# A change to a kernel

A Trainium2 kernel in raw Bass. Each change is traced through the code before it is run; then its result is given, and at the end why.

## The inputs

From the reference program:

~~~python
D_MODEL = 1024
BATCH = 1
SEQ = 256
DEPTH = 2
N_EVEN = (DEPTH + 1) // 2
N_ODD = DEPTH // 2
A_WIDTH = D_MODEL // 2
A_HEADS = 4
A_HEAD_DIM = A_WIDTH // A_HEADS
MLSTM_CHUNK = 128
CONV_WIDTH = 5
B_WIDTH = D_MODEL - A_WIDTH
B_GROUPS = 4
B_GROUP_DIM = B_WIDTH // B_GROUPS
SGU_CHUNK = 128
AB_IN = 4 * A_WIDTH + 4 * A_HEADS + 2 * B_WIDTH
C_HEADS = 16
C_NOPE = 64
C_ROPE = 32
C_V = 64
Q_LORA = 384
KV_LORA = 256
C_IN = Q_LORA + KV_LORA + C_ROPE
ROPE_BASE = 10000.0
Q_BLOCK = 128
D_FF = 4 * D_MODEL
EPS = 1e-6
DEPTH_2 = 1
N_HEADS = 16
HEAD_DIM = D_MODEL // N_HEADS
N_MIXERS = 2
CHUNK = 64
LEFT_CHUNKS = 8
BAND = (LEFT_CHUNKS + 1) * CHUNK
REL_CLIP = 128
N_REL = (CHUNK - 1) + REL_CLIP + 1
D_FF_2 = int(math.ceil(D_MODEL * 8 / 3 / 256) * 256)
N_A_LAYERS = (DEPTH_2 + N_MIXERS - 1) // N_MIXERS
RMS_EPS = 1e-6
_drawn_inputs = setup_inputs
def setup_inputs(seed=0):
    out = dict(first_inputs(seed))
    for name, value in second_inputs(seed + 1).items():
        if name != "x":
            out[name + "_2"] = value
    return out
def setup_inputs(seed=0):
    import zlib
    import numpy as np
    out = dict(_drawn_inputs(seed))
    spreads = {}
    factors = {'ab_norm': 2.903,
     'ab_head_g': 7.141,
     'ab_v_g': 7.022,
     'ab_bs': 7.614,
     'c_norm': 8.0,
     'c_q_g': 8.0,
     'c_kv_g': 8.0,
     'g_pre_mix_2': 3.263,
     'g_post_mix_2': 3.514,
     'g_pre_ffn_2': 3.67,
     'g_post_ffn_2': 4.847}
    for name, (base, spread) in spreads.items():
        noise = np.random.default_rng([zlib.crc32(name.encode()), seed]).standard_normal(out[name].shape)
        drawn = base * np.exp(spread * noise) if base else spread * noise
        out[name] = __import__('jax').numpy.asarray(drawn.astype(out[name].dtype))
    for name, factor in factors.items():
        out[name] = (out[name] * factor).astype(out[name].dtype)
    return out
~~~

## The kernel

This version passes the check below. Parts that the changes do not touch are left out, as marked.

~~~python
import math
from contextlib import ExitStack
import concourse.bass as bass
import numpy as np
from concourse import mybir
F32 = mybir.dt.float32
F32R = mybir.dt.float32r
I32 = mybir.dt.int32
ALU = mybir.AluOpType
ACT = mybir.ActivationFunctionType
AX = mybir.AxisListType
P = 128
D = 1024
KB = D // P
S = 256
TB = S // P
PIECE = 2048
# ... lines 18 to 22 left out
B_W, B_G = 512, 4
C_H, C_NOPE, C_ROPE, C_V = 16, 64, 32, 64
C_QK = C_NOPE + C_ROPE
HALF = C_ROPE // 2
# ... lines 27 to 39 left out
P_QK, P_VA, P_VB, P_U, P_OA, P_AOUT = 0, 4, 6, 8, 10, 12
# ... lines 41 to 44 left out
P_COUT = P_UKV + 2
# ... lines 46 to 49 left out
P_GLU = P_O2 + 4
PIECES = P_GLU + 3 * GC
QK_ORDER = (0, 2, 1, 3)
T_AB, T_AMIX, T_FFN0, T_C, T_LAT, T_CMIX, T_FFN1, T_2, T_2MIX, T_GLU = range(10)
# ... lines 54 to 62 left out
VEC = {"ab_norm": 0, "ab_head_g": 8, "ab_bs": 12, "c_norm": 16, "c_q_g": 24, "c_kv_g": 27,
# ... lines 64 to 80 left out
PAIRS = {t: (2, 3, 0, 1) if t == T_AMIX else tuple(range(T_BANKS[t])) for t in range(len(T_BANKS))}
# ... lines 82 to 87 left out
def build(nc, d, out):
    ctx = ExitStack()
    with ctx:
# ... lines 91 to 95 left out
        raw = sb("raw", [P, RING, PIECE])
        w_hi = sb("w_hi", [P, RING, PIECE], F32R)
        w_lo = sb("w_lo", [P, RING, PIECE], F32R)
# ... lines 99 to 101 left out
        h_hi, h_lo = h_both[:, :, 0, :], h_both[:, :, 1, :]
# ... lines 103 to 162 left out
        ws_raw = g_act[:, 2, :].rearrange("p (g t) -> p g t", g=B_G)
# ... lines 164 to 217 left out
        first_half = sem("first_half")
        arrived = [sem(f"arrived{i}") for i in range(RING)]
        hi_ready = sem("hi_ready")
        lo_ready = sem("lo_ready")
        hi_half = sem("hi_half")
        lo_half = sem("lo_half")
        piece_used = sem("piece_used")
        x_loaded = [sem(f"x_loaded{tb}") for tb in range(TB)]
        norm_loaded = sem("norm_loaded")
        vecs_loaded = sem("vecs_loaded")
        ws_loaded = sem("ws_loaded")
# ... lines 229 to 255 left out
        h_hi_ready = sem("h_hi_ready")
# ... lines 257 to 323 left out
        def rows_of(w, k0, k1):
            return w.rearrange("(k p) n -> p k n", p=P)[:, k0:k1, :]
        def cols_of(w, k0, k1, c0, c1):
            return w.rearrange("(k p) n -> p k n", p=P)[:, k0:k1, c0:c1]
        ab_w, c_w, qkv = d["ab_w_in"][0], d["c_w_in"][0], d["w_qkv_2"][0]
        SRC = {}
        for j in range(4):
            SRC[P_QK + j] = cols_of(ab_w, 0, KB, QK_ORDER[j] * CH, (QK_ORDER[j] + 1) * CH)
        for first, c0 in ((P_VA, 1024), (P_OA, 1536), (P_U, w_uv0), (P_VB, w_uv0 + B_W)):
            for j in range(2):
                half = 1 - j if first == P_OA else j
                SRC[first + j] = cols_of(ab_w, 4 * half, 4 * half + 4, c0, c0 + 512)
        for first, w in ((P_AOUT, d["ab_w_out"][0]), (P_COUT, d["c_w_out"][0]), (P_O2, d["w_o_2"][0])):
            for j in range(4):
                rows = PAIRS[T_AMIX][j] if first == P_AOUT else j
                SRC[first + j] = rows_of(w, 2 * rows, 2 * rows + 2)
        for j, (k0, k1) in enumerate(((0, 3), (3, 6), (6, 8))):
            SRC[P_CIN + j] = rows_of(c_w, k0, k1)
        for j in range(2):
            SRC[P_UKV + j] = cols_of(d["c_w_ukv"][0], 0, 2, j * 1024, (j + 1) * 1024)
        for j in range(3):
            SRC[P_UQ + j] = cols_of(d["c_w_uq"][0], 0, 3, j * 512, (j + 1) * 512)
        for j in range(8):
            c0 = (j % 2) * D + (j // 2) * CH
            SRC[P_QK2 + j] = cols_of(qkv, 0, KB, c0, c0 + CH)
        for n in range(2):
            for j in range(2):
                SRC[P_V2 + 2 * n + j] = cols_of(qkv, 4 * j, 4 * j + 4, 2 * D + n * 512, 2 * D + (n + 1) * 512)
        def width(n):
            if n in SRC:
                return SRC[n].shape[1] * SRC[n].shape[2]
            return PIECE
# ... lines 356 to 367 left out
        def t_base(t):
            return sum(T_BANKS[:t])
# ... lines 370 to 375 left out
        def bank(b, n=1):
            return psum[:, b:b + n, :].rearrange("p b c -> p (b c)")
# ... lines 378 to 383 left out
        def col(name, i):
            c = VEC[name] + i
            return cols[:, c:c + 1]
        def gain(t, k):
            if t == T_AB:
                return col("ab_norm", k)
# ... lines 390 to 404 left out
        def load_vec(engine, name):
            r0, v = VEC[name], d[name]
            if name == "ab_conv":
                v = v[0].rearrange("w (k p) -> (w k) p", p=P)
            elif name == "ab_bs":
                v = v[0]
            elif name == "final_norm":
                v = v.rearrange("(k p) -> k p", p=P)
            else:
                v = v.rearrange("l (k p) -> (l k) p", p=P)
            return engine.dma_start(vecs[r0:r0 + v.shape[0], :], v)
        block = ctx.enter_context(nc.Block())
        @block.sync
        def _(sp):
            def load(n, slot, src, wide=PIECE, a=None):
                if not (isinstance(n, int) and n < RING):
                    sp.wait_ge(lo_ready, n - RING + 1)
                dst = raw[:, slot, 0:wide].rearrange("p (a b) -> p a b", a=a)
                sp.dma_start(dst, src).then_inc(arrived[slot], 16)
            def load_static(n):
                load(n, n % RING, SRC[n], width(n), SRC[n].shape[1])
            def ffn(first, w1, w2):
# ... lines 427 to 429 left out
                with sp.Fori(0, (FC - 1) // 3) as i:
# ... lines 431 to 436 left out
            def glu(first):
# ... lines 438 to 440 left out
                load(first, first % RING, wg[:, :, 0:CH], a=KB)
                load(first + 1, (first + 1) % RING, wu[:, :, 0:CH], a=KB)
                with sp.Fori(0, GC - 1) as c:
                    n = first + 2
                    load(n + 3 * c, n % RING, wg[:, :, bass.ds((c + 1) * CH, CH)], a=KB)
                    load(n + 1 + 3 * c, (n + 1) % RING, wu[:, :, bass.ds((c + 1) * CH, CH)], a=KB)
                    load(n + 2 + 3 * c, (n + 2) % RING, wd[:, bass.ds(2 * c, 2), :], a=2)
# ... lines 448 to 469 stand in the diff
            sp.dma_start(pos_i[:, :], d["positions"][0].rearrange("(t p) -> p t", p=P),
                         allow_slow_non_contiguous=True).then_inc(pos_loaded, 16)
            sp.dma_start(rel_t[:, :], d["rel_bias_2"][0]).then_inc(rel_loaded, 16)
            for n in range(RING + 3, P_FFN0):
                load_static(n)
            ffn(P_FFN0, d["ffn_w1"][0], d["ffn_w2"][0])
            for n in range(P_CIN, P_FFN1):
# ... lines 477 to 482 left out
            for tb in range(TB):
                for half in range(2):
                    cs = slice(half * 512, (half + 1) * 512)
                    sp.wait_ge(x_ready, X_AT["out"] + 2 * tb + half + 1)
                    sp.dma_start(out_v[:, tb, cs], x[:, tb, cs]).then_inc(x_stored, 16)
            sp.wait_ge(x_stored, 16 * 2 * TB)
# ... lines 489 to 602 left out
        def _(act):
# ... lines 604 to 608 left out
            def hi(n):
                if n >= PIECES:
                    return
                act.wait_ge(arrived[n % RING], 16 * (n // RING + 1))
                if n >= RING:
                    act.wait_ge(piece_used, n - RING + 1)
                for dst, src in zip(views(n, w_hi, False), views(n, raw, True)):
                    ins = act.activation(dst, src, ACT.Copy)
                ins.then_inc(hi_ready, 1)
            def hi_quarter(n, c):
                if c == 0:
                    act.wait_ge(arrived[n % RING], 16 * (n // RING + 1))
                    act.wait_ge(piece_used, n - RING + 1)
                cs = slice(c * PIECE // 4, (c + 1) * PIECE // 4)
                ins = act.activation(w_hi[:, n % RING, cs], raw[:, n % RING, cs], ACT.Copy)
                if c == 3:
                    ins.then_inc(hi_ready, 1)
            def hi_loop(n0, i):
                slot = n0 % RING
                act.wait_ge(arrived[slot], 16 * (n0 // RING + 1) + 32 * i)
                act.wait_ge(piece_used, n0 - RING + 1 + 6 * i)
                act.activation(w_hi[:, slot, :], raw[:, slot, :], ACT.Copy).then_inc(hi_ready, 1)
            def turn(t, *part_of):
                part_of = part_of or (None,)
                for at, q in list(enumerate(PAIRS[t]))[slice(*part_of)]:
                    act.wait_ge(turned, turned_base(t) + at + 1)
                    if t == T_FFN0 and q == PAIRS[T_AMIX][3]:
                        act.wait_ge(piece_used, P_AOUT + 4)
                    for k in range(2 * q, min(2 * q + 2, T_BLOCKS[t])):
                        g = gain(t, k)
                        ins = act.activation(h_hi[:, k, :], bank(4 + q)[:, (k % 2) * S:(k % 2 + 1) * S], ACT.Copy,
                                             scale=1.0 if g is None else g)
                    ins.then_inc(h_hi_ready, 1)
            def mix_hi(t, q, pv, b):
                act.wait_ge(pv, 4 * q + 4)
                act.activation(mix_part(t, q, h_hi, g_hi), blocks(b), ACT.Copy).then_inc(h_hi_ready, 1)
# ... lines 645 to 655 left out
            def row_out(n, b):
                act.wait_ge(row_spread, n + 1)
                act.activation(r_row[:, :], bank(b)[:, 0:S], ACT.Copy).then_inc(row_ready, 1)
            def rs(name, i=0):
                c = JOBS[name][0] + i
                return rstd[:, c:c + 1]
            load_vec(act, "ab_norm").then_inc(norm_loaded, 16)
            act.dma_start(gw_raw[:, :, :], w_in[:, :, 4 * A_W:4 * A_W + 16]).then_inc(gw_loaded, 16)
# ... lines 664 to 683 stand in the diff
            act.activation(wsT[:, :, :], bank(1).rearrange("p (g t) -> p g t", g=B_G), ACT.Copy)
            act.activation(cols[:, KB:], bank(3)[:, KB:VECS], ACT.Copy).then_inc(cols_ready, 1)
            act.wait_ge(gate_abs, 1)
            step(act.activation(g_exp[0:ROWS, :], g_abs[0:ROWS, :], ACT.Exp, scale=-1.0))
            act.activation(g_ln[0:ROWS, :], g_exp[0:ROWS, :], ACT.Ln, bias=1.0).then_inc(gate_ln, 1)
            def silu(j):
                act.wait_ge(conv_done, j + 1)
                act.wait_ge(conv_pool, j + 1)
# ... lines 692 to 694 left out
            def conv_taps(j):
# ... lines 696 to 699 left out
                for t in range(TAPS):
                    dst = taps[:, j % 2, (t - 1) * S:t * S] if t else qk_conv[:, b, :]
                    ins = act.activation(dst, qk_pad[:, b, t:t + S], ACT.Copy, scale=col("ab_conv", 8 * t + b))
                ins.then_inc(taps_ready, 1)
            hi(P_QK + RING)
            for j in range(1, 4):
                hi(P_QK + j + RING)
                conv_taps(j - 1)
            act.wait_ge(rstd_ready, JOB_AT["ab1"] + 1)
            hi(P_VA + RING)
# ... lines 710 to 713 left out
            for tb in range(TB):
                act.activation(v_ext[:, tb, :, 0:A_D], bank(4 + tb).rearrange("p (h e) -> p h e", h=A_H), ACT.Copy,
                               scale=rs(f"ab{tb}"))\
                    .then_inc(evac_v, 1)
            hi(P_VA + 1 + RING)
            act.wait_ge(cols_turned, 1)
            tc = bank(6)[:, 0:4 * ROWS].rearrange("p (q t e) -> p q t e", q=2, t=TB)
            act.activation(a_col[:, :, :], tc[:, 0], ACT.Copy).then_inc(gcols_ready, 1)
# ... lines 722 to 733 left out
            hi(P_VB + RING)
# ... lines 735 to 738 left out
            hi(P_VB + 1 + RING)
# ... lines 740 to 743 left out
            hi(P_U + RING)
# ... lines 745 to 748 left out
            hi(P_U + 1 + RING)
            hi(P_OA + RING)
            turn(T_AMIX, 0, 2)
# ... lines 752 to 754 left out
            hi(P_OA + 1 + RING)
            hi(P_AOUT + RING)
            turn(T_AMIX, 2, 4)
            for j in range(1, 3):
                hi(P_AOUT + j + RING)
# ... lines 760 to 762 left out
            def ffn(first, hb, t, jobs, x_at, between=None):
                turn(t)
                hi(first + RING - 1)
                squares_x(jobs, x_at, (3, 4))
                def hidden(c, r):
                    act.wait_ge(mul_out, hb + c + 1)
                    act.activation(g_hi[:, r, :], g_mul[:, r, :], ACT.Copy).then_inc(g_hi_ready, 1)
                hidden(0, 0)
                hi(first + RING)
                def chunk(c, j, i):
                    n = first + 1 + 2 * j
                    hidden(c + 1, (j + 1) % 3)
                    if isinstance(i, int):
                        hi(n + 6 * i + RING)
                        hi(n + 6 * i + 1 + RING)
# ... lines 778 to 788 left out
            turn(T_C)
            hi(P_CIN + RING - 1)
            squares_x(("c0", "c1"), X_AT["c"], (3, 4))
            act.wait_ge(rstd_ready, JOB_AT["c1"] + 1)
            hi(P_CIN + RING)
# ... lines 794 to 797 left out
            def turn_latent_q(tb):
                for n, ks in enumerate(LATENT_Q):
                    act.wait_ge(turned, turned_base(T_LAT) + 2 * tb + n + 1)
                    for k in ks:
                        b, at = LATENT_AT[k]
                        ins = act.activation(h_hi[:, k, tb * P:(tb + 1) * P],
                                             bank(b)[:, at + tb * P:at + (tb + 1) * P], ACT.Copy,
                                             scale=gain(T_LAT, k))
                    ins.then_inc(h_hi_ready, 1)
            def turn_latent_kv():
                act.wait_ge(turned, turned_base(T_LAT + 1))
                for k in LATENT_KV:
                    b, at = LATENT_AT[k]
                    ins = act.activation(h_hi[:, k, :], bank(b)[:, at:at + S], ACT.Copy, scale=gain(T_LAT, k))
                ins.then_inc(h_hi_ready, 1)
            turn_latent_q(0)
            squares_latent(0)
            hi(P_CIN + 1 + RING)
            turn_latent_q(1)
            squares_latent(1)
            hi(P_CIN + 2 + RING)
            def q_out(j):
                act.wait_ge(piece_used, P_UQ + j + 1)
                act.wait_ge(q_scaled, 2)
                for tb in range(TB):
                    ins = act.activation(q_tok[:, tb, j * 512:(j + 1) * 512], bank(UQ_BANKS[j] + tb), ACT.Copy,
# ... lines 824 to 826 left out
            hi(P_UQ + RING)
            act.wait_ge(krr_turned, 1)
            act.activation(krT[C_NOPE:C_QK, :], psum[C_NOPE:C_QK, 4, 0:S], ACT.Copy).then_inc(krT_ready, 1)
            turn_latent_kv()
            for j in range(1, 3):
                q_out(j)
                hi(P_UQ + j + RING)
            def k_out(j):
                act.wait_ge(k_made, j + 1)
                act.activation(kfT[0:C_NOPE, 8 * j:8 * j + 8:2, :],
                               bank((6, 2)[j], 2)[0:C_NOPE, :].rearrange("p (h t) -> p h t", h=4), ACT.Copy)\
                    .then_inc(evac_k, 1)
            def qf_out(n):
                act.wait_ge(qf_turned, n + 1)
                act.activation(qfT[0:C_QK, 2 * n:2 * n + 2, :],
                               bank(QF_BANKS[n])[0:C_QK, :].rearrange("p (h t) -> p h t", h=2), ACT.Copy)\
# ... lines 843 to 852 left out
            for half in range(TB):
                ins = act.activation(v_tok[:, half, 512:], bank(4 + half), ACT.Copy)
# ... lines 855 to 863 left out
            def copy_pc(h):
# ... lines 865 to 867 left out
                act.activation(probT_of(h), bank(2 + h % 2), ACT.Copy).then_inc(at_ptsb[0], 1)
# ... lines 869 to 880 left out
            for j in range(3):
                hi(P_COUT + j + RING)
            ffn(P_FFN1, FC, T_FFN1, ("ffn10", "ffn11"), X_AT["ffn1"])
            turn(T_2)
            hi(P_V2 + RING - 1)
            squares_x(("fin0", "fin1"), X_AT["fin"], (3, 4))
            hi(P_V2 + RING)
            squares_x(("pre0", "pre1"), X_AT["pre"])
            for n in range(2):
# ... lines 890 to 893 left out
                for tb in range(TB):
                    act.activation(v2[:, tb, n * 512:(n + 1) * 512], bank(2 * n + tb), ACT.Copy,
                                   scale=r_both[:, tb:tb + 1]).then_inc(evac_v2, 1)
                hi(P_V2 + 2 * n + 1 + RING)
                if n == 0:
                    hi(P_V2 + 2 + RING)
            def copy_pt(h):
# ... lines 901 to 903 left out
                act.activation(probT_of(h)[:, 0:3 * P], bank(4 + h % 2)[:, 0:3 * P], ACT.Copy).then_inc(at_ptsb[1], 1)
# ... lines 905 to 912 left out
            for j in range(8):
# ... lines 914 to 921 left out
                if j < 7:
                    hi(P_QK2 + j + RING)
# ... lines 924 to 937 left out
            hi(P_O2 + RING)
# ... lines 939 to 948 left out
            def turn_glu(tb):
                for q in range(KB // 2):
                    act.wait_ge(turned, turned_base(T_GLU) + tb * KB // 2 + q + 1)
                    for k in (2 * q, 2 * q + 1):
                        at = (k % 2) * S + tb * P
                        ins = act.activation(h_hi[:, k, tb * P:(tb + 1) * P], bank(4 + q)[:, at:at + P], ACT.Copy,
                                             scale=gain(T_GLU, k))
                    ins.then_inc(h_hi_ready, 1)
            squares_0(4, "pm0", 1.0)
            hi(P_GLU)
# ... lines 959 to 961 left out
            hi(P_GLU + 1)
            turn_glu(1)
            squares_x(("glu0", "glu1"), X_AT["glu"])
            hi(P_GLU + RING - 1)
# ... lines 966 to 970 left out
            def glu_hi(c, r):
                act.wait_ge(mul_out, hb + c + 1)
                act.activation(g_hi[:, r, :], g_mul[:, r, :], ACT.Copy).then_inc(g_hi_ready, 1)
            silu_glu(0, 0)
            hi(first + RING)
            glu_hi(0, 0)
            hi(first + 1 + RING)
            def glu_chunk(c, j, i):
                n = first + 2 + 3 * j
                silu_glu(c + 1, (j + 1) % 2)
                ahead = hi if isinstance(i, int) else hi_loop
# ... lines 982 to 998 left out
        def _(dve):
# ... lines 1000 to 1004 left out
            def lo(n):
                if n >= PIECES:
                    return
                dve.wait_ge(hi_ready, n + 1)
                for dst, src, high in zip(views(n, w_lo, False), views(n, raw, True), views(n, w_hi, False)):
                    ins = dve.tensor_tensor(dst, src, high, ALU.subtract)
                ins.then_inc(lo_ready, 1)
            def lo_quarter(n, c):
                if c == 0:
                    dve.wait_ge(hi_ready, n + 1)
                cs = slice(c * width(n) // 4, (c + 1) * width(n) // 4)
                ins = dve.tensor_tensor(w_lo[:, n % RING, cs], raw[:, n % RING, cs], w_hi[:, n % RING, cs],
                                        ALU.subtract)
                if c == 3:
                    ins.then_inc(lo_ready, 1)
            def lo_loop(n0, i):
                slot = n0 % RING
                dve.wait_ge(hi_ready, n0 + 1 + 6 * i)
                dve.tensor_tensor(w_lo[:, slot, :], raw[:, slot, :], w_hi[:, slot, :], ALU.subtract)\
                    .then_inc(lo_ready, 1)
            def turn(t, *part_of):
                part_of = part_of or (None,)
                for at, q in list(enumerate(PAIRS[t]))[slice(*part_of)]:
                    dve.wait_ge(h_hi_ready, t_base(t) + at + 1)
                    for k in range(2 * q, min(2 * q + 2, T_BLOCKS[t])):
                        g = gain(t, k)
                        ins = dve.scalar_tensor_tensor(
                            out=h_lo[:, k, :], in0=bank(4 + q)[:, (k % 2) * S:(k % 2 + 1) * S],
                            scalar=1.0 if g is None else g, in1=h_hi[:, k, :], op0=ALU.mult, op1=ALU.subtract)
                    ins.then_inc(h_lo_ready, 1)
# ... lines 1035 to 1049 left out
            def seam(stage, last, t, jobs=None):
# ... lines 1051 to 1055 left out
                turn(t, 0, 1)
                residual(stage, last, 1, 1, jobs)
                turn(t, 1, 2)
                lo_quarter(last + 2, 2)
                turn(t, 2, 4)
# ... lines 1061 to 1063 left out
                    dve.tensor_scalar(diag[:, tb, :], ident[:, :], cols_of_r[tb], None, ALU.mult)\
                        .then_inc(diag_ready, 1)
            step(dve.memset(qk_pad[:, :, 0:PAD], 0.0))
            step(dve.memset(qk_pad[:, :, PAD + S:], 0.0))
            step(dve.memset(v_ext[:, :, :, A_D:A_D + 1], 1.0))
            step(dve.memset(ones_row[0:ROWS, :], 1.0))
            for t in (cumf, m_row):
# ... lines 1071 to 1092 stand in the diff
            fg = f_row[0:ROWS, :]
            step(dve.tensor_tensor(fg, bank(7)[0:ROWS, 0:S], r_row[0:ROWS, :], ALU.mult))
            dve.tensor_tensor(i_row[0:ROWS, :], bank(7)[2 * QUAD:2 * QUAD + ROWS, 0:S],
                              r_row[2 * QUAD:2 * QUAD + ROWS, :], ALU.mult)
            step(dve.tensor_scalar(fg, fg, gb_col[0:ROWS, 1:2], None, ALU.add))
            dve.scalar_tensor_tensor(out=g_abs[0:ROWS, :], in0=fg, scalar=-1.0, in1=fg, op0=ALU.mult, op1=ALU.max)\
                .then_inc(gate_abs, 1)
            lo(2)
            dve.wait_ge(cols_ready, 2)
            dve.tensor_tensor(gain2[:, :], cols[:, VEC["final_norm"]:VEC["final_norm"] + KB],
                              cols[:, VEC["g_pre_mix_2"]:VEC["g_pre_mix_2"] + KB], ALU.mult)
            dve.wait_ge(gate_ln, 1)
            step(dve.scalar_tensor_tensor(out=fg, in0=fg, scalar=0.0, in1=g_ln[0:ROWS, :], op0=ALU.min,
                                          op1=ALU.subtract))
            one = ones_row[0:ROWS, :]
            fore, back_ = slice(0, A_H), slice(QUAD, ROWS)
            step(dve.tensor_tensor_scan(cumf[fore, :], one[fore, :], f_row[fore, :], 0.0, ALU.mult, ALU.add))
            step(dve.tensor_tensor_scan(cumf[back_, ::-1], one[back_, :], f_row[back_, ::-1], 0.0, ALU.mult, ALU.add))
            step(dve.scalar_tensor_tensor(out=a_row[0:ROWS, :], in0=i_row[0:ROWS, :], scalar=gb_col[0:ROWS, 0:1],
                                          in1=cumf[0:ROWS, :], op0=ALU.add, op1=ALU.subtract))
# ... lines 1113 to 1116 left out
            def qk_out(j):
                dve.wait_ge(piece_used, P_QK + j + 1)
# ... lines 1119 to 1136 left out
            lo(3)
            qk_out(1)
            lo(4)
            conv(0)
            qk_out(2)
            lo(5)
            conv(1)
            qk_out(3)
            lo(6)
            lo(7)
            conv(2)
            lo(8)
# ... lines 1149 to 1198 left out
            lo(P_VB + RING)
            for u in range(2 * A_H):
# ... lines 1201 to 1205 left out
                if u == 2:
                    lo(P_VB + 1 + RING)
                if u == 4:
                    lo(P_U + RING)
                if u == 5:
                    lo(P_U + 1 + RING)
# ... lines 1212 to 1216 left out
            turn(T_AMIX, 0, 2)
            c1 = JOBS["ha"][0]
            dve.tensor_reduce(ssq[:, c1:c1 + 8], sq_g, AX.X, ALU.add).then_inc(ss_dve, 1)
            lo(P_OA + RING)
# ... lines 1221 to 1225 left out
            lo(P_OA + 1 + RING)
            turn(T_AMIX, 2, 4)
            lo(P_AOUT + RING)
# ... lines 1229 to 1251 left out
            lo(P_FFN0)
            seam(0, P_AOUT + 3, T_FFN0)
            def ffn(first, hb, t_next, jobs, stage, between=None):
                lo(first + RING - 1)
                def low(c, r):
                    dve.wait_ge(mul_out, hb + c + 1)
                    dve.wait_ge(g_hi_ready, hb + c + 1)
                    dve.tensor_tensor(g_lo[:, r, :], g_mul[:, r, :], g_hi[:, r, :], ALU.subtract)\
# ... lines 1260 to 1274 left out
                lo(first + RING)
                if between:
                    between()
                for c in range(1, FC):
                    n = first + 2 * c - 1
                    hidden(c, n)
                    lo(n + RING)
                    if c < FC - 1:
                        lo(n + 1 + RING)
# ... lines 1284 to 1286 left out
            lo(P_CIN - 1 + RING)
            def rope(first, second, out_lo, out_hi, cos, sin, t):
# ... lines 1289 to 1292 left out
                dve.tensor_tensor(out_lo, t[0], t[1], ALU.subtract)
                return dve.tensor_tensor(out_hi, t[2], t[3], ALU.add)
            def turn_latent_q(tb):
                for n, ks in enumerate(LATENT_Q):
                    dve.wait_ge(h_hi_ready, t_base(T_LAT) + 2 * tb + n + 1)
                    for k in ks:
                        b, at = LATENT_AT[k]
                        ins = dve.scalar_tensor_tensor(
                            out=h_lo[:, k, tb * P:(tb + 1) * P], in0=bank(b)[:, at + tb * P:at + (tb + 1) * P],
                            scalar=gain(T_LAT, k), in1=h_hi[:, k, tb * P:(tb + 1) * P], op0=ALU.mult,
                            op1=ALU.subtract)
                    ins.then_inc(h_lo_ready, 1)
            def turn_latent_kv():
                dve.wait_ge(h_hi_ready, t_base(T_LAT + 1))
                for k in LATENT_KV:
                    b, at = LATENT_AT[k]
                    ins = dve.scalar_tensor_tensor(
                        out=h_lo[:, k, :], in0=bank(b)[:, at:at + S],
                        scalar=gain(T_LAT, k), in1=h_hi[:, k, :], op0=ALU.mult, op1=ALU.subtract)
# ... lines 1312 to 1337 left out
            cs = [trig[:, i].unsqueeze(2).to_broadcast([P, TB, C_H, HALF]) for i in range(2)]
            dve.wait_ge(evac_q, 3)
            for tb in range(TB):
                rope(qv[:, tb, :, C_NOPE:C_NOPE + HALF], qv[:, tb, :, C_NOPE + HALF:],
                     qv[:, tb, :, C_NOPE:C_NOPE + HALF], qv[:, tb, :, C_NOPE + HALF:],
                     cs[0][:, tb], cs[1][:, tb], [t[:, tb] for t in rp]).then_inc(q_roped, 1)
# ... lines 1344 to 1361 left out
            def mix_lo(t, q, b):
                dve.wait_ge(h_hi_ready, t_base(t) + q + 1)
                dve.tensor_tensor(mix_part(t, q, h_lo, g_lo), blocks(b), mix_part(t, q, h_hi, g_hi), ALU.subtract)\
# ... lines 1365 to 1390 left out
            for j in range(2):
                lo(P_COUT + j + RING)
            seam(2, P_COUT + 3, T_FFN1)
            ffn(P_FFN1, FC, T_2, ("ffn10", "ffn11"), 3)
            lo(P_V2 + RING - 1)
            dve.wait_ge(rows2_loaded, 48)
            for tb in range(TB):
                rs_wait(f"fin{tb}")
                for half in range(2):
                    cs = slice(half * 512, (half + 1) * 512)
                    dve.scalar_tensor_tensor(out=x[:, tb, cs], in0=x[:, tb, cs], scalar=rs(f"fin{tb}"),
                                             in1=fin_row[:, cs], op0=ALU.mult, op1=ALU.mult).then_inc(x_ready, 1)
# ... lines 1403 to 1408 left out
            for j in range(4):
                lo(P_V2 + j + RING)
# ... lines 1411 to 1423 left out
            for j in range(8):
# ... lines 1425 to 1438 left out
                if j < 7:
                    lo(P_QK2 + j + RING)
# ... lines 1441 to 1445 left out
            lo(P_O2 + 2)
            mix_lo(T_2MIX, 2, OUT2[2])
            mix_lo(T_2MIX, 3, OUT2[3])
            lo(P_O2 + RING)
            def add_normed(tb, job):
                rs_wait(job)
                for half in range(2):
                    cs = slice(half * 512, (half + 1) * 512)
                    dve.scalar_tensor_tensor(out=x[:, tb, cs], in0=xn[:, tb, cs], scalar=rs(job),
                                             in1=x[:, tb, cs], op0=ALU.mult, op1=ALU.add).then_inc(x_ready, 1)
# ... lines 1456 to 1460 left out
            def weigh_1(job, pre, row, half):
                dve.wait_ge(ss_act, SS_ACT.index(job + ("h", "")[half]) + 1)
                cs = slice(half * 512, (half + 1) * 512)
                return dve.scalar_tensor_tensor(out=xn[:, 1, cs], in0=bank(2 + half), scalar=pre,
                                                in1=row[:, cs], op0=ALU.mult, op1=ALU.mult)
            def turn_glu(tb):
                for q in range(KB // 2):
                    dve.wait_ge(h_hi_ready, t_base(T_GLU) + tb * KB // 2 + q + 1)
                    for k in (2 * q, 2 * q + 1):
                        at = (k % 2) * S + tb * P
                        ins = dve.scalar_tensor_tensor(
                            out=h_lo[:, k, tb * P:(tb + 1) * P], in0=bank(4 + q)[:, at:at + P], scalar=gain(T_GLU, k),
                            in1=h_hi[:, k, tb * P:(tb + 1) * P], op0=ALU.mult, op1=ALU.subtract)
                    ins.then_inc(h_lo_ready, 1)
            post_norm_0("pm0", 1.0, pm_row)
            lo(P_GLU)
# ... lines 1477 to 1481 left out
            lo(P_GLU + 1)
            rs_wait("glu1")
            diagonal([rs("glu0"), rs("glu1")])
            lo(P_GLU + RING - 1)
# ... lines 1486 to 1495 left out
            def glu_lo(c, r):
                dve.wait_ge(g_hi_ready, hb + c + 1)
                dve.tensor_tensor(g_lo[:, r, :], g_mul[:, r, :], g_hi[:, r, :], ALU.subtract).then_inc(g_lo_ready, 1)
            dve.wait_ge(row_ready, 3)
            glu_scale(0, 0, first, 0)
            lo(first + RING)
            glu_mul(0, 0, first + 1)
            glu_lo(0, 0)
            lo(first + 1 + RING)
            def glu_chunk(c, j, i):
                n = first + 2 + 3 * j
                r = (j + 1) % 2
                ahead = lo if isinstance(i, int) else lo_loop
# ... lines 1509 to 1528 left out
        def _(pe):
            def product(dst, stat, mov, first, last, shared=False):
                pe.matmul(dst, stat[0], mov[0], start=first, stop=False, skip_group_check=shared)
                pe.matmul(dst, stat[0], mov[1], start=False, stop=False, skip_group_check=shared)
                return pe.matmul(dst, stat[1], mov[0], start=False, stop=last, skip_group_check=shared)
            def h_block(k, tb=None, t=None):
                if tb is None:
                    return h_hi[:, k, :], h_lo[:, k, :]
                if t == T_2MIX:
                    return [mix_part(t, k // 2, a, b)[:, k % 2, tb * P:(tb + 1) * P]
                            for a, b in ((h_hi, g_hi), (h_lo, g_lo))]
                return h_hi[:, k, tb * P:(tb + 1) * P], h_lo[:, k, tb * P:(tb + 1) * P]
            def split(n):
                pe.wait_ge(lo_ready, n + 1)
# ... lines 1543 to 1548 left out
                        ins.then_inc(turned, 1)
            def turn_late(x_at):
                turn_x(x_at, 0, 1, 3)
                turn_x(x_at, 1, 1, 4)
            def turn(t, parts=None):
                n = T_BLOCKS[t]
                if parts is None:
# ... lines 1556 to 1562 stand in the diff
                        pe.wait_ge(xn_ready, XN_AT[t] + count)
                    for k in range(k0, k1):
                        at = (k % 2) * S + tb * P
                        ins = pe.transpose(bank(4 + k // 2)[:, at:at + P],
                                           (x if t == T_AB else xn)[:, tb, k * P:(k + 1) * P], ident[:, :])
                        if tb == TB - 1 and (k % 2 or k == n - 1):
                            ins.then_inc(turned, 1)
            def h_wait(t, k):
                pe.wait_ge(h_lo_ready, t_base(t) + PAIRS[t].index(k // 2) + 1)
            def stationary_slice(slot, t, b, i, between=None, first_use=False):
                wh = w_hi[:, slot, :].rearrange("p (k c) -> p k c", k=KB)
                wl = w_lo[:, slot, :].rearrange("p (k c) -> p k c", k=KB)
                f = i // 2
                for k in range((i % 2) * KB // 2, (i % 2 + 1) * KB // 2):
                    if first_use and f == 0 and k % 2 == 0:
                        h_wait(t, k)
                    ins = product(bank(b)[:, f * S:(f + 1) * S],
                                  (wh[:, k, f * P:(f + 1) * P], wl[:, k, f * P:(f + 1) * P]),
# ... lines 1581 to 1588 left out
            def stationary_both(slot, b):
                wh = w_hi[:, slot, :].rearrange("p (k c) -> p k c", k=KB)
                wl = w_lo[:, slot, :].rearrange("p (k c) -> p k c", k=KB)
                for f in range(2):
                    cs = slice(f * P, (f + 1) * P)
                    for k in range(KB):
                        pe.matmul(bank(b + f), wh[:, k, cs], h_both[:, k, :, :].rearrange("p u s -> p (u s)"),
                                  start=k == 0, stop=False, skip_group_check=True)
                        ins = pe.matmul(bank(b + f)[:, 0:S], wl[:, k, cs], h_hi[:, k, :],
                                        start=False, stop=k == KB - 1, skip_group_check=True)
                ins.then_inc(piece_used, 1)
            def stationary_seam(slot, t, b, x_at):
                wh = w_hi[:, slot, :].rearrange("p (k c) -> p k c", k=KB)
                wl = w_lo[:, slot, :].rearrange("p (k c) -> p k c", k=KB)
                for q in range(KB // 2):
                    h_wait(t, 2 * q)
                    for f in range(2):
                        for k in (2 * q, 2 * q + 1):
                            ins = product(bank(b)[:, f * S:(f + 1) * S],
                                          (wh[:, k, f * P:(f + 1) * P], wl[:, k, f * P:(f + 1) * P]),
# ... lines 1609 to 1612 left out
            def moving_slice(first, j, banks, i, t=None, half=None):
                if i == 0:
                    split(first + j)
                wh, wl = part(w_hi, first + j, 4), part(w_lo, first + j, 4)
                tb = i // 2
                if t is not None and tb == 0:
                    h_wait(t, 4 * j + 2 * (i % 2))
                for k in (2 * (i % 2), 2 * (i % 2) + 1):
                    ins = product(bank(banks[tb]), h_block(4 * (j if half is None else half) + k, tb),
                                  (wh[:, k, :], wl[:, k, :]), j == 0 and k == 0, j == 1 and k == 3)
# ... lines 1623 to 1628 left out
            def out_cols(act_of, n_slot, tb, h, first, last):
                wh = w_hi[:, n_slot, :].rearrange("p (k c) -> p k c", k=2)
                wl = w_lo[:, n_slot, :].rearrange("p (k c) -> p k c", k=2)
                for k in range(2):
                    ins = product(bank(2 * tb + h), act_of(k, tb),
                                  (wh[:, k, h * 512:(h + 1) * 512], wl[:, k, h * 512:(h + 1) * 512]),
# ... lines 1635 to 1661 left out
            def mixed(t, j):
                k0 = 2 * PAIRS[t][j]
                return lambda k, tb: h_block(k0 + k, tb, t)
            def mixed_wait(first, t, j):
                split(first + j)
                h_wait(t, 2 * PAIRS[t][j])
# ... lines 1668 to 1671 left out
            def spread_row(n, b):
                pe.wait_ge(diag_ready, 2 * n + 2)
                for tb in range(TB):
                    ins = pe.matmul(bank(b)[:, tb * P:(tb + 1) * P], ones[:, :], diag[:, tb, :], start=True, stop=True)
                ins.then_inc(row_spread, 1)
            def warm(n, b=2):
                for _ in range(n):
                    pe.matmul(bank(b)[:, 0:P], ones[:, :], ones[:, :], start=True, stop=True)
            pe.wait_ge(ones_ready, 1)
            warm(4)
            pe.wait_ge(ident_ready, 1)
# ... lines 1683 to 1711 stand in the diff
                              (gw_hi[:, k, 0:3 * QUAD + A_H], gw_lo[:, k, 0:3 * QUAD + A_H]), h_block(k),
                              k == 0, k == KB - 1)
            ins.then_inc(gates_done, 1)
            pe.wait_ge(ws_loaded, 16)
            for g in range(B_G):
# ... lines 1717 to 1722 stand in the diff
            pe.wait_ge(cols_ready, 2)
            stationary((P_QK + 2) % RING, T_AB, QK_ORDER[2])
            split(P_QK + 3)
            stationary((P_QK + 3) % RING, T_AB, QK_ORDER[3])
            pe.wait_ge(rows_ready, 1)
            pe.wait_ge(row_ready, 1)
            for q, rows in enumerate((a_row, mt_row)):
# ... lines 1730 to 1785 left out
            for j in range(2):
                for i in range(4):
# ... lines 1788 to 1794 left out
                    if j == 1 and i == 1:
                        turn(T_AMIX, parts=[(0, 4, 8, None), (1, 4, 8, None)])
            def turn_heads():
                pe.wait_ge(unit_done, 2 * A_H)
                turn(T_AMIX, parts=[(0, 0, 4, 1), (1, 0, 4, 2)])
# ... lines 1800 to 1832 left out
            def turn_latent(tb, k0, k1):
                pe.wait_ge(xn_ready, XN_AT[T_LAT] + (2 if k0 else 0) + tb + 1)
                for k in range(k0, k1):
# ... lines 1836 to 1840 left out
            def latent_wait(n):
                pe.wait_ge(h_lo_ready, t_base(T_LAT) + n + 1)
            def latent_in(j, tb):
                n, (k0, k1) = P_CIN + j, ((0, 3), (3, 6), (6, 8))[j]
                wh, wl = part(w_hi, n, k1 - k0), part(w_lo, n, k1 - k0)
                for k in range(k0, k1):
                    if j == 1 and tb == 1 and k == k0 + 1:
                        turn_latent(0, 0, 3)
                    if tb == 0:
                        h_wait(T_C, k)
                    for b, c0, c1 in ((0, 0, Q_LORA), (1, Q_LORA, C_IN)):
                        ins = product(bank(2 * tb + b)[:, 0:c1 - c0], h_block(k, tb),
                                      (wh[:, k - k0, c0:c1], wl[:, k - k0, c0:c1]), k == 0, k == KB - 1)
# ... lines 1854 to 1864 left out
            for j in range(3):
                n = P_UQ + j
                split(n)
                wh, wl = part(w_hi, n, 3), part(w_lo, n, 3)
                if j:
                    pe.wait_ge(latent_read, j)
                for tb in range(TB):
# ... lines 1872 to 1879 left out
                    for k in range(3):
# ... lines 1881 to 1884 left out
                        ins = product(bank(UQ_BANKS[j] + tb), h_block(k, tb), (wh[:, k, :], wl[:, k, :]),
# ... lines 1886 to 1902 left out
            for j in range(2):
                n = P_UKV + j
                split(n)
                wh, wl = part(w_hi, n, 2), part(w_lo, n, 2)
                pe.wait_ge(evac_q, 2 + j)
                for pair in range(4):
                    hs = slice(pair * P, (pair + 1) * P)
                    for k in range(2):
                        ins = product(bank((6, 2)[j], 2)[:, pair * S:(pair + 1) * S],
                                      (wh[:, k, hs], wl[:, k, hs]), h_block(3 + k), k == 0, k == 1)
# ... lines 1913 to 1918 left out
                for tb in range(TB):
                    for k in range(2):
                        ins = product(bank((0, 4)[j] + tb), h_block(3 + k, tb), (wh[:, k, 512:], wl[:, k, 512:]),
# ... lines 1922 to 1947 left out
            def c_pv(h):
# ... lines 1949 to 1953 left out
                if h % 4 == 1 and h >= 8:
                    h_wait(T_CMIX, 2 * (h // 4 - 2))
# ... lines 1956 to 1967 left out
            def c_out(j, tb, h, ks=(0, 1)):
                wh = w_hi[:, (P_COUT + j) % RING, :].rearrange("p (k c) -> p k c", k=2)
                wl = w_lo[:, (P_COUT + j) % RING, :].rearrange("p (k c) -> p k c", k=2)
                cs = slice(h * 512, (h + 1) * 512)
# ... lines 1972 to 2078 left out
            h_wait(T_2MIX, 2)
# ... lines 2080 to 2111 left out
            wh = w_hi[:, P_GLU % RING, :].rearrange("p (k c) -> p k c", k=KB)
            wl = w_lo[:, P_GLU % RING, :].rearrange("p (k c) -> p k c", k=KB)
            for q in range(KB // 2):
                pe.wait_ge(h_lo_ready, t_base(T_GLU) + KB // 2 + q + 1)
# ... lines 2116 to 2180 left out
~~~

## The check

Each version is built for the chip and then run in the instruction-level simulator with its race detector on. The run must end, and the outputs must be finite and agree with the reference within bounds. A version can fail by a data race, a semaphore race, a deadlock, NaN or inf, wrong values, a read of memory that it has not written, or a refusal by the build. The simulator fills memory that was never written with NaN and refuses most reads of bytes that still belong to an earlier tile.

## Change 1, to the kernel above

~~~diff
--- before.py
+++ after.py
@@ -448,22 +448,22 @@
                 n = first + 3 * GC - 1
                 load(n, n % RING, wd[:, 2 * GC - 2:2 * GC, :], a=2)
             x_v = d["x"][0].rearrange("(t p) c -> p t c", p=P)
-            for tb in range(TB):
-                sp.dma_start(x[:, tb, :], x_v[:, tb, :]).then_inc(x_loaded[tb], 16)
             halves = raw[:, 0, :].rearrange("p (k c) -> p k c", k=KB)
-            sp.dma_start(halves[:, 0:KB // 2, :], SRC[P_QK][:, 0:KB // 2, :]).then_inc(first_half, 16)
-            sp.dma_start(halves[:, KB // 2:, :], SRC[P_QK][:, KB // 2:, :]).then_inc(arrived[0], 16)
+            for c in range(2):
+                cs, ks = slice(c * D // 2, (c + 1) * D // 2), slice(c * KB // 2, (c + 1) * KB // 2)
+                sp.dma_start(x[:, :, cs], x_v[:, :, cs]).then_inc(x_loaded[c], 16)
+                sp.dma_start(halves[:, ks, :], SRC[P_QK][:, ks, :]).then_inc((first_half, arrived[0])[c], 16)
             for n in range(1, RING):
                 load_static(n)
+            for name in VEC:
+                if name != "ab_norm":
+                    load_vec(sp, name).then_inc(vecs_loaded, 16)
+            sp.dma_start(ws_raw[:, :, :], d["ab_ws"][0].rearrange("g t s -> t g s")).then_inc(ws_loaded, 16)
             sp.wait_ge(rows_zero, 1)
             for g in range(4):
                 q, back = g % 2, g // 2
                 sp.dma_start(gb_col[back * QUAD:back * QUAD + A_H, q:q + 1],
                              d["ab_gate_b"][0, g * A_H:(g + 1) * A_H].unsqueeze(1)).then_inc(ab_small, 16)
-            sp.dma_start(ws_raw[:, :, :], d["ab_ws"][0].rearrange("g t s -> t g s")).then_inc(ws_loaded, 16)
-            for name in VEC:
-                if name != "ab_norm":
-                    load_vec(sp, name).then_inc(vecs_loaded, 16)
             for n in range(RING, RING + 3):
                 load_static(n)
             sp.dma_start(vg_row, d["ab_v_g"][0].partition_broadcast(P)).then_inc(vg_loaded, 16)
@@ -664,20 +664,19 @@
             act.wait_ge(vecs_turned, 1)
             act.activation(cols[:, 0:KB], bank(0)[:, 0:KB], ACT.Copy).then_inc(cols_ready, 1)
             act.wait_ge(cols_ready, 1)
-            for c in range(2):
-                turn(T_AB, 2 * c, 2 * c + 2)
-                act.wait_ge((first_half, arrived[0])[c], 16)
-                cs = slice(c * PIECE // 2, (c + 1) * PIECE // 2)
-                act.activation(w_hi[:, 0, cs], raw[:, 0, cs], ACT.Copy).then_inc((hi_half, hi_ready)[c], 1)
+            turn(T_AB, 0, 3)
+            act.wait_ge(arrived[0], 16)
+            act.activation(w_hi[:, 0, PIECE // 2:], raw[:, 0, PIECE // 2:], ACT.Copy).then_inc(hi_ready, 1)
+            turn(T_AB, 3, 4)
             act.wait_ge(gw_loaded, 16)
             act.wait_ge(gw_zero, 1)
             for q in range(2):
                 ins = act.activation(gate_groups(q, gw_hi), gate_groups(q, None), ACT.Copy)
             ins.then_inc(gw_hi_ready, 1)
+            for c in range(2):
+                act.wait_ge(x_loaded[c], 16)
             for tb in range(TB):
-                act.wait_ge(x_loaded[tb], 16)
                 squares(x[:, tb, :], JOBS["ab0"][0] + tb)
-            hi(1)
             hi(2)
             row_out(0, 6)
             act.wait_ge(vecs_turned, 2)
@@ -1071,22 +1070,29 @@
                 step(dve.memset(t[0:ROWS, :], 0.0))
             dve.memset(gb_col[0:ROWS, :], 0.0).then_inc(rows_zero, 1)
             dve.wait_ge(cols_ready, 1)
-            for c in range(2):
-                turn(T_AB, 2 * c, 2 * c + 2)
+            def low_half(c):
                 cs = slice(c * PIECE // 2, (c + 1) * PIECE // 2)
                 dve.wait_ge((hi_half, hi_ready)[c], 1)
                 dve.tensor_tensor(w_lo[:, 0, cs], raw[:, 0, cs], w_hi[:, 0, cs], ALU.subtract)\
                     .then_inc((lo_half, lo_ready)[c], 1)
+            dve.wait_ge(first_half, 16)
+            dve.tensor_copy(w_hi[:, 0, 0:PIECE // 2], raw[:, 0, 0:PIECE // 2]).then_inc(hi_half, 1)
+            low_half(0)
+            turn(T_AB, 0, 3)
+            low_half(1)
+            turn(T_AB, 3, 4)
             dve.wait_ge(gw_hi_ready, 1)
             dve.wait_ge(gw_zero, 2)
             for q in range(2):
                 ins = dve.tensor_tensor(gate_groups(q, gw_lo), gate_groups(q, None), gate_groups(q, gw_hi),
                                         ALU.subtract)
             ins.then_inc(gw_ready, 1)
+            dve.wait_ge(arrived[1], 16)
+            dve.tensor_copy(w_hi[:, 1, :], raw[:, 1, :]).then_inc(hi_ready, 1)
+            lo(1)
             dve.wait_ge(ident_ready, 1)
             rs_wait("ab1")
             diagonal([rs("ab0"), rs("ab1")])
-            lo(1)
             dve.wait_ge(gates_done, 1)
             dve.wait_ge(row_ready, 1)
             dve.wait_ge(ab_small, 64)
@@ -1556,7 +1562,7 @@
                     parts = [(tb, 0, n, tb + 1) for tb in range(TB)]
                 for tb, k0, k1, count in parts:
                     if t == T_AB:
-                        pe.wait_ge(x_loaded[tb], 16)
+                        pe.wait_ge(x_loaded[k0 // (KB // 2)], 16)
                     elif count is None:
                         pe.wait_ge(sgu_read, 2)
                     else:
@@ -1683,29 +1689,32 @@
             pe.wait_ge(norm_loaded, 16)
             pe.transpose(bank(0)[:, 0:KB], vecs[0:KB, :], ident[0:KB, 0:KB]).then_inc(vecs_turned, 1)
             warm(3)
-            turn(T_AB)
-            warm(8)
+            def turn_first(c):
+                turn(T_AB, [(tb, k, k + 2, None) for k in (4 * c, 4 * c + 2) for tb in range(TB)])
+            turn_first(0)
+            warm(4)
             pe.wait_ge(cols_ready, 1)
             wh = w_hi[:, 0, :].rearrange("p (k c) -> p k c", k=KB)
             wl = w_lo[:, 0, :].rearrange("p (k c) -> p k c", k=KB)
             for g in range(2):
                 for term in range(3):
-                    if term == 0:
-                        pe.wait_ge((hi_half, hi_ready)[g], 1)
-                        pe.wait_ge(h_hi_ready, t_base(T_AB) + 2 * g + 2)
-                    if term == 2:
-                        pe.wait_ge((lo_half, lo_ready)[g], 1)
-                    for f in range(2):
-                        for k in range(4 * g, 4 * g + 4):
-                            if term == 1 and f == 0 and k % 2 == 0:
-                                h_wait(T_AB, k)
-                            ins = pe.matmul(bank(0)[:, f * S:(f + 1) * S],
-                                            (wl if term == 2 else wh)[:, k, f * P:(f + 1) * P],
-                                            (h_lo if term == 1 else h_hi)[:, k, :],
-                                            start=term == 0 and f == 0 and k == 0,
-                                            stop=term == 2 and k == KB - 1, skip_group_check=True)
+                    if term < 2:
+                        pe.wait_ge(((hi_half, hi_ready), (lo_half, lo_ready))[term][g], 1)
+                    for q in (2 * g, 2 * g + 1):
+                        if term == 0:
+                            pe.wait_ge(h_hi_ready, t_base(T_AB) + q + 1)
+                        if term == 2:
+                            h_wait(T_AB, 2 * q)
+                        for f in range(2):
+                            for k in (2 * q, 2 * q + 1):
+                                ins = pe.matmul(bank(0)[:, f * S:(f + 1) * S],
+                                                (wl if term == 1 else wh)[:, k, f * P:(f + 1) * P],
+                                                (h_lo if term == 2 else h_hi)[:, k, :],
+                                                start=term == 0 and f == 0 and k == 0,
+                                                stop=term == 2 and k == KB - 1, skip_group_check=True)
+                    if g == 0 and term == 0:
+                        turn_first(1)
             ins.then_inc(piece_used, 1)
-            spread_row(0, 6)
             pe.wait_ge(gw_ready, 1)
             for k in range(KB):
                 ins = product(bank(7)[0:3 * QUAD + A_H, 0:S],
@@ -1717,6 +1726,7 @@
                 pe.transpose(bank(1)[:, g * P:(g + 1) * P], ws_raw[:, g, :], ident[:, :])
             pe.wait_ge(vecs_loaded, 16 * (len(VEC) - 1))
             pe.transpose(bank(3)[:, 0:VECS], vecs[:, :], ident[0:VECS, 0:VECS]).then_inc(vecs_turned, 1)
+            spread_row(0, 6)
             split(P_QK + 1)
             stationary((P_QK + 1) % RING, T_AB, QK_ORDER[1])
             split(P_QK + 2)
~~~

### Trace

1. The diff, hunk by hunk.
- SP: x is loaded by column halves (`x_loaded[c]` now means half c, all tokens), interleaved with the two halves of piece 0. The `vecs` and `ws_raw` loads move ahead of `sp.wait_ge(rows_zero, 1)`.
- ACT: `turn(T_AB, 0, 3)`, the second half of `w_hi` slot 0 with `hi_ready`, `turn(T_AB, 3, 4)`. `hi(1)` is removed and `squares` now follows both x waits.
- DVE: a `tensor_copy` makes the first half of `w_hi` slot 0 (`hi_half`). Another makes all of slot 1 and increments `hi_ready`, with `lo(1)` directly after.
- PE `turn`: the x wait is indexed by `k0 // (KB // 2)`.
- PE start: `turn_first`, and the first matmul's terms reordered on bank 0 (transposes to banks 4 to 7).
- PE: `spread_row(0, 6)` moves behind the vector transpose.

2. x loading. `x_v[:, :, cs]` is 128 by 2 by 512, the same shape as its destination. `turn_first(0)` has k0 = 0 and 2, index 0; `turn_first(1)` has 4 and 6, index 1. `squares` reads full rows, after `act.wait_ge(x_loaded[c], 16)` for both halves. Each semaphore gets one DMA and 16, so these waits name complete transfers.

3. Moved `vecs` and `ws_raw` loads. Does a memset guarded by `rows_zero` cover these bytes? The printed memsets before `rows_zero` touch `qk_pad`, `v_ext`, `ones_row`, `cumf`, `m_row`, `gb_col`; none is `vecs` or `ws_raw`. The `ab_norm` rows were already loaded by ACT without such a wait, and the early transpose reads only `vecs[0:KB, :]`, rows that `norm_loaded` covers. `gb_col` loads stay behind `rows_zero`. Lines 1061 to 1063 do not change this on what is printed.

4. Turn counts. With `parts` ordered (0,0,2), (1,0,2), (0,2,4), (1,2,4), `turned` rises at tb = 1, k = 1 and k = 3: values 1 and 2, each after both token blocks of its bank. `turn_first(1)` gives 3 and 4 for banks 6 and 7. ACT waits for 1, 2, 3, then 4. That agrees.

5. Can the start deadlock? DVE needs `first_half`, makes `hi_half`, then `low_half(0)` makes `lo_half`. ACT turns q = 0, 1 after `turn_first(0)`. PE term 0 of g = 0 needs `hi_half` and `h_hi_ready` 1 and 2, all available without PE progress beyond `turn_first(0)`. Then `turn_first(1)` lets ACT do q = 2, then half 1 of slot 0, then q = 3. DVE's `turn(T_AB, 0, 3)` and `low_half(1)` follow. PE's g = 0 term 2 needs DVE's q = 0 and 1; g = 1 needs `hi_ready` 1 and q = 2, 3. No cycle shows here.

6. PSUM bank 0. The vector transpose is read by ACT before `cols_ready`, which PE awaits before matmuls. The only start is g = 0, term 0, f = 0, k = 0. It clears the bank's bits; the f = 1 columns then overwrite at k = 0 and accumulate later, as the Trainium skill's PSUM page describes. The three terms hi·hi, lo·hi, hi·lo cover k 0 to 7. `turn_first(1)` in between writes banks 6 and 7, another bank.

7. Banks 6 and 7. `spread_row(0, 6)` overwrites bank 6 after DVE read q = 2: PE passed `h_wait(T_AB, 4)` and `h_wait(T_AB, 6)` in g = 1 term 2. DVE's q = 2 and 3 in turn wait on ACT's `h_hi_ready`, so ACT's reads are finished too. The gates on bank 7 have the same cover. Both are ordered.

8. `spread_row` moved. DVE's `diagonal` needs rs "ab1", fed by ACT's squares. ACT's `row_out(0, 6)` waits for `row_spread` 1 and only then for `vecs_turned` 2. PE transposes `vecs` first, needing only DMA completions that SP issues early. No cycle closes.

9. `hi_ready`. Formerly the printed increments were all ACT's: pieces 0, 1, 2, and so on. Now piece 0 is ACT's `.then_inc(hi_ready, 1)`, piece 1 is DVE's `dve.tensor_copy(w_hi[:, 1, :], raw[:, 1, :]).then_inc(hi_ready, 1)`, and piece 2 is ACT's `hi(2)`. Is value 2 always piece 1?

10. ACT's path to `hi(2)` after piece 0: q = 3 of the turn, `gw_loaded`, `gw_zero`, the gate copy, `x_loaded`, the squares, then inside `hi` only `act.wait_ge(arrived[2], 16)`, provided RING is 3. That value is consistent with `hi(P_QK + RING)` following `hi(2)` and with `lo(3)`; for larger RING the slot is still 2 and the count 16. The `piece_used` wait is skipped for n below RING. No printed line waits for DVE's piece 1.

11. DVE's path to its increment: `gw_hi_ready`, `gw_zero`, the subtraction, then `dve.wait_ge(arrived[1], 16)`, the copy. It does not wait on ACT's `hi(2)`. The two increments are therefore unordered.

12. Now `lo(1)` does `dve.wait_ge(hi_ready, 2)`. With hi_ready = 1 after piece 0, the second unit can come from DVE's copy or from ACT's `hi(2)`. If ACT is first, the wait passes while DVE's 2048-element copy may still be in flight, and the subtract reads `w_hi[:, 1, :]` behind it. Does DVE queue order save this? The Trainium skill's Vector engine page says its DRAIN does not make a same-engine read after write safe and that a semaphore does remove the stale read; here that semaphore is ambiguous.

13. Other waits on `hi_ready`. `low_half(1)` and PE's g = 1 want 1, and the first unit is always ACT's, since DVE's increment follows `low_half(1)`. `lo(2)` wants 3, which needs all three. The next, `hi(P_QK + RING)`, comes after `row_out`, which depends on `diagonal`, after `lo(1)`, so it is ordered. Only the wait for 2 is open.

14. New operands: `tensor_copy` from fp32 SBUF into float32r SBUF on DVE, same partitions, is the kind of output the ACT copy had; the raw reads are covered by `first_half` and `arrived[1]`. No illegal operand is visible.

15. Weighing. The start-up order, banks and counts hold up. The one fault is `hi_ready` shared by ACT and DVE: the wait for 2 in `lo(1)` can be met by `hi(2)` or by the slot 1 copy. A race detector is expected to report that as a semaphore race; the in-flight copy read by `lo(1)` is its consequence and ranks behind it. The forecast is a semaphore race.

Verdict before the run: it fails with a semaphore race (chance of passing: 14 in 100).

### Result

The version failed with a semaphore race.

~~~text
SemaphoreRace: DVE (I-1620) waits for semaphore $104 hi_ready >= 2, which can be met by DVE (I-1618) (incremented it to 2) and also by Activation (I-608) (incremented it to 3): on hardware the wait may pass after either.
~~~

## Trying a fix

Step 12 found it: DVE's wait `hi_ready >= 2` (I-1620) is the one in `lo(1)`; DVE's slot 1 copy (I-1618) raised the count to 2 and ACT's unordered `hi(2)` (I-608) to 3. The repair tried here orders ACT's increment after DVE's.

~~~diff
--- before.py
+++ after.py
@@ -678,4 +678,5 @@
             for tb in range(TB):
                 squares(x[:, tb, :], JOBS["ab0"][0] + tb)
+            act.wait_ge(hi_ready, 2)
             hi(2)
             row_out(0, 6)
~~~

ACT's increment for piece 2 now follows DVE's for piece 1, so `lo(1)` can count only piece 1 and `lo(2)` needs piece 2. DVE reaches its copy on `gw_hi_ready`, which ACT gives earlier, and `arrived[1]`, so no cycle appears. PE's wait for 1 stays safe because DVE waits for 1 before incrementing. What remains is a hidden fault in left-out lines or in DVE's float32r copy. Chance of passing: 85 in 100.

The patched version passed the check.

The pass confirms that `act.wait_ge(hi_ready, 2)` before `hi(2)` removes the race without a deadlock; the patched version was not run on a chip. It cures the fault and keeps all of the change. What it gives up is an overlap: ACT's slot 2 copy can no longer start before DVE's slot 1 copy has ended. The forecast's doubt about left-out lines and the float32r copy did not come true in the simulator.

## Why change 1 failed

The message reports a wait that can pass on either of two unordered increments while the other is still missing. An increment that a wait does not count is safe when it is ordered after the wait, or after the increments that the wait counted. Before the change, ACT's own program order kept the printed increments of pieces 0, 1 and 2 in sequence.

On a chip the result could be wrong (not run): if ACT's unit comes first, the subtract may read the slot 1 `w_hi` just behind its writer.

The trace in hindsight. The forecast was right. Steps 9 to 12 decided it, and they hold. Step 13's claim about `lo(2)` recounts correctly: 3 needs all three units. Steps 3 and 10 lean on left-out lines: the rest of the memsets, and the value of RING, which step 10 infers from `hi(P_QK + RING)` and `lo(3)`. The patched version, which passed the same check, settles in the simulator the doubts of steps 3, 5 to 8 and 14 about memsets, deadlock, bank order and the new copies, since it leaves those lines as they were and adds only one wait on ACT.

To carry over. When part of a counted series of increments moves to another engine, check each wait on that semaphore: if either engine can supply the unit it waits for while the other's is still missing, and nothing orders the two, the value no longer names one piece.
